# A change to a kernel

A Trainium2 kernel in Tile. Each change is traced through the code before it is run; then its result is given, and at the end why.

## The inputs

From the reference program:

~~~python
D_MODEL = 1024
BATCH = 1
SEQ = 256
DEPTH = 2
HEAD_DIM = 64
N_RET_HEADS = 6
N_ATTN_HEADS = 6
N_GMLP_GROUPS = 4
GMLP_GROUP_DIM = 64
RET_WIDTH = N_RET_HEADS * HEAD_DIM
ATTN_WIDTH = N_ATTN_HEADS * HEAD_DIM
GMLP_WIDTH = N_GMLP_GROUPS * GMLP_GROUP_DIM
MIX_WIDTH = RET_WIDTH + ATTN_WIDTH + GMLP_WIDTH
IN_PROJ_WIDTH = 4 * RET_WIDTH + 3 * ATTN_WIDTH + 2 * GMLP_WIDTH
RET_CHUNK = 128
GMLP_CHUNK = 128
DILATED_PATTERNS = ((128, 1), (512, 4), (2048, 16))
ROPE_THETA = 10000.0
FFN_HIDDEN = ((8 * D_MODEL + 3 * 256 - 1) // (3 * 256)) * 256
EPS = 1e-6
DEPTH_2 = 1
GRID_W = 64
CTX_LEN = 256
SSD_EXPAND = 2
D_INNER = SSD_EXPAND * D_MODEL
SSD_HEADDIM = 64
SSD_HEADS = D_INNER // SSD_HEADDIM
SSD_GROUPS = 4
SSD_STATE = 128
SSD_CONV = 5
SSD_CHUNK = 128
D_BC = SSD_GROUPS * SSD_STATE
D_XBC = D_INNER + 2 * D_BC
POOL_WINDOWS = (2, 4, 8, 16)
POOL_WIDTH = D_MODEL
POOL_GROUPS = len(POOL_WINDOWS)
POOL_GROUP_DIM = POOL_WIDTH // POOL_GROUPS
MOE_GROUPS = 4
def setup_inputs(seed=0):
    out = dict(first_inputs(seed))
    for name, value in second_inputs(seed + 1).items():
        if name != "x":
            out[name + "_2"] = value
    return out
def setup_inputs(seed=0):
    import zlib
    import numpy as np
    out = dict(_drawn_inputs(seed))
    spreads = {}
    factors = {'ctx_2': 8.0,
     'c_ctx_2': 8.0,
     'b_gate_2': 6.802,
     'conv_b_2': 57.187,
     'd_skip_2': 64.0,
     'ssd_norm_g_2': 5.235,
     'ln2_b_2': 2.971,
     'b_router_group_2': 20.561,
     'b_router_expert_2': 8.0}
    for name, (base, spread) in spreads.items():
        noise = np.random.default_rng([zlib.crc32(name.encode()), seed]).standard_normal(out[name].shape)
        drawn = base * np.exp(spread * noise) if base else spread * noise
        out[name] = __import__('jax').numpy.asarray(drawn.astype(out[name].dtype))
    for name, factor in factors.items():
        out[name] = (out[name] * factor).astype(out[name].dtype)
    return out
~~~

## The kernel

This version passes the check below. Parts that the changes do not touch are left out, as marked.

~~~python
import math
from contextlib import ExitStack
import numpy as np
import concourse.bass as bass
import concourse.tile as tile
from concourse import mybir
F32 = mybir.dt.float32
F32R = mybir.dt.float32r
I32 = mybir.dt.int32
AF = mybir.ActivationFunctionType
OP = mybir.AluOpType
AX = mybir.AxisListType
# ... lines 13 to 26 left out
RING = 5
NSPL = 4
# ... lines 29 to 49 left out
RING_C = 0
NM = 11
RING_A = 5
RING_B = 2
YPRE = (2.0, 1.0, 0.6, 0.2)
BR_X = (3, 4)
# ... lines 56 to 70 left out
V_N = 288
# ... lines 72 to 76 left out
C_ID = 544
# ... lines 78 to 85 left out
def consts():
# ... lines 87 to 110 left out
    for g, k in enumerate((2, 4, 8, 16)):
# ... lines 112 to 125 left out
def prep(inputs):
# ... lines 127 to 136 left out
    za = np.stack([np.stack([kpn(w_in[l][:, c:c + 384], 4, 384)[0] for _, c in Z_CHUNKS]) for l in range(DEPTH)])
# ... lines 138 to 184 left out
Z_INDEX = {n: i for i, (n, _) in enumerate(Z_CHUNKS)}
class Task:
    def __init__(self, gen):
        self.gen, self.due, self.after, self.done = gen, 0.0, None, False
# ... lines 189 to 198 left out
class Emit:
    def __init__(self, ctx, tc, A, out):
# ... lines 201 to 207 left out
        self.rawp = ec(tc.tile_pool(name="rawp", bufs=RING))
        self.smp = ec(tc.tile_pool(name="smp", bufs=22))
        self.mp = ec(tc.tile_pool(name="mp", bufs=NM))
        self.pa = ec(tc.tile_pool(name="pa", bufs=4, space=PSUM))
# ... lines 212 to 215 left out
        self.pr = ec(tc.tile_pool(name="pr", bufs=1))
        self.mw = ec(tc.tile_pool(name="mw", bufs=1))
        self.ar = ec(tc.tile_pool(name="ar", bufs=NA4))
        self.hip = ec(tc.tile_pool(name="hip", bufs=NSPL))
        self.lop = ec(tc.tile_pool(name="lop", bufs=NSPL))
# ... lines 221 to 225 left out
        self.fx = fx = [pr.tile([P, n], F32, name=f"fx{i}") for i, n in enumerate((C_ID, V_N + 256, 512, 512))]
        self.cst, self.vec, self.csr = fx[0], fx[1][:, :V_N], fx[1][:, V_N:]
        self.cs, self.cwt, self.ones = fx[2][:, :256], fx[2][:, 256:384], fx[2][:, 384:]
        self.csil, self.modT, self.mcol = fx[3][:, :256], fx[3][:, 256:288], fx[3][:, 288:320]
        self.cs, self.csr = (v.rearrange("p (t i j k) -> p t i j k", t=2, i=2, j=2) for v in (self.cs, self.csr))
        self.cwt = self.cwt.rearrange("p (t h) -> p t h", t=2)
        self.csil = self.csil.rearrange("p (k c) -> p k c", k=8)
        self.modT = self.modT.rearrange("p (i j t) -> p i j t", i=2, j=4)
        nc.sync.dma_start(self.cp, A["cst"][:, C_ID:])
        for n in range(2):
            for t in range(2):
                nc.sync.dma_start(self.x[t][:, n * 512:(n + 1) * 512], A["x"][:, t, n * 512:(n + 1) * 512])
            if n == 0:
                nc.sync.dma_start(self.vec, A["vec"])
        self.neg_half = per.tile([P, 16], F32, name="neg_half")
        nc.vector.memset(self.neg_half, -0.5)
        nc.scalar.activation(self.small(1), self.neg_half[:, :1], AF.Tanh)
        nc.vector.memset(self.ones, 1.0)
        self.rsm = pr.tile([P, R_N], F32, name="rsm")
        self.vr = pr.tile([P, 288], F32, name="vr")
        self.pos = pr.tile([P, 2], I32, name="pos")
        nc.scalar.dma_start(self.pos, A["pos"])
        nc.scalar.dma_start(self.cst[:, C_INV:], A["cst"][:, C_INV:C_ID])
        self.st_dram = self.dram.tile([P, 2, 16, P], F32, name="st_dram")
        self.sr_dram = self.dram.tile([2, 4, 4, 8, P], F32, name="sr_dram")
        self.sg_dram = self.dram.tile([4, 32, 8, P], F32, name="sg_dram")
        self.md_dram = self.dram.tile([2, 8, P], F32, name="md_dram")
    def spawn(self, gen):
        t = Task(gen)
        self.tasks.append(t)
        self.step(t)
        return t
    def step(self, t):
        old, self.busy = self.busy, True
        r = next(t.gen, self)
        self.busy = old
        if r is self:
            t.done = True
            self.tasks.remove(t)
        elif isinstance(r, Task):
            t.after, t.due = r, 0.0
        else:
            t.after, t.due = None, self.clk + r
    def ready(self, t):
        return self.clk >= t.due and (t.after is None or t.after.done)
    def poll(self):
        if self.busy:
            return
        for t in list(self.tasks):
            if not t.done and self.ready(t):
                self.step(t)
    def join(self, t):
        while not t.done:
            due = [x for x in self.tasks if x.after is None or x.after.done]
            x = min(due, key=lambda x: x.due)
            self.clk = max(self.clk, x.due)
            self.step(x)
    def mm(self, out, l, r, start=True, stop=True, cost=1.0):
        self.nc.tensor.matmul(out, l, r, start=start, stop=stop)
        n = 1
        for v in out.shape[1:]:
            n *= v
        self.clk += cost * max(n, 64) * (1 if r.dtype == F32R else 4) / 2400.0
    def tr(self, out, src, ident=None):
        self.nc.tensor.transpose(out, src, self.ident if ident is None else ident)
        self.clk += 0.21
    def mm3(self, ps, lh, ll, rh, rl, first, last):
        self.mm(ps, lh, rh, first, False)
        self.mm(ps, lh, rl, False, False)
        self.mm(ps, ll, rh, False, last)
        self.poll()
    def start_plan(self, plan):
        self.plan = plan
        self.start_experts()
        self.il = self.live = self.isp = self.half_i = self.nsp = 0
        self.iu = 0
        self.ready_halves, self.pending_lo = [], []
        self.loaded = {}
        self.pump_loads()
    def pump_loads(self):
        while self.il < len(self.plan) and self.live < RING:
            kind, key, src, n = self.plan[self.il]
            raw = self.rawp.tile([P, 2048], F32, tag="raw", name=f"raw_{self.il}")
            h = n // 2 if self.il == 0 else n
            for o in range(0, n, h):
                self.nc.sync.dma_start(raw[:, o:o + h], src[:, o:o + h])
# ... lines 312 to 318 stand in the diff
        self.pump_loads()
        limit += self.nsp
        while self.pending_lo:
            lo, src, hi, eng = self.pending_lo.pop(0)
            eng.tensor_tensor(lo, src, hi.bitcast(F32), op=OP.subtract)
        while self.nsp < min(NSPL, limit):
            while self.isp < len(self.plan) and self.plan[self.isp][0] == "raw":
                self.isp += 1
            if self.isp >= len(self.plan) or self.isp not in self.loaded:
                break
            kind, key, src, n = self.plan[self.isp]
            raw = self.loaded[self.isp]
            h = n // 2
            self.n += 1
            hi = self.hip.tile([P, 1024], F32R, tag="hi", name=f"hi_{self.n}")[:, :h]
            lo = self.lop.tile([P, 1024], F32R, tag="lo", name=f"lo_{self.n}")[:, :h]
            s = raw[:, self.half_i * h:(self.half_i + 1) * h]
            if key[0] == "vo":
                sv = s.rearrange("p (k n) -> p k n", n=512)
                g = self.gate_row[:, key[1] * 512:(key[1] + 1) * 512]
                self.nc.gpsimd.tensor_tensor(sv, sv, g[:, None, :].to_broadcast([P, 2, 512]), op=OP.mult)
            self.nc.scalar.activation(hi, s, AF.Copy)
            self.pending_lo.append((lo, s, hi, self.nc.gpsimd if (key[0], self.half_i) in POOL_LO else self.nc.vector))
            self.ready_halves.append((key, self.half_i, hi, lo))
            self.nsp += 1
            self.half_i += 1
            if self.half_i == 2:
                self.half_i = 0
                del self.loaded[self.isp]
                self.isp += 1
                self.live -= 1
                self.pump_loads()
    def half(self, key, i):
        self.pump()
        if any(p[2] is self.ready_halves[0][2] for p in self.pending_lo):
            self.pump()
        k, j, hi, lo = self.ready_halves.pop(0)
        assert (k, j) == (key, i), (k, j, key, i)
        return hi, lo
    def done(self, n=1):
        self.nsp -= n
    def raw(self, key):
        while self.plan[self.iu][1] != key:
            assert self.plan[self.iu][0] != "raw", (self.plan[self.iu][1], key)
            self.iu += 1
        if self.iu not in self.loaded:
            self.pump_loads()
        t = self.loaded.pop(self.iu)
        self.iu += 1
        return t
    def raw_done(self):
        self.live -= 1
        self.pump_loads()
    def ps(self, pool):
        self.n += 1
        return pool.tile([P, 512], F32, tag=pool.name, name=f"{pool.name}{self.n}_{self.ph}")
    def pA(self):
        return self.ps(self.pa)
    def pB(self):
        return self.ps(self.pb)
    def pT(self):
        return self.ps(self.pt)
    def a4(self, name, dt=F32):
        self.n += 1
        return self.ar.tile([P, 1024], dt, tag="a4", name=f"{name}_{self.n}")
    def b4(self, name):
        self.n += 1
        return self.ar2.tile([P, 1024], F32, tag="b4", name=f"{name}_{self.n}")
    def m(self, n=512, dt=F32):
        self.n += 1
        return self.mp.tile([P, 512], dt, tag="m", name=f"m_{self.n}")[:, :n]
    def small(self, a, b=None):
        self.n += 1
        v = self.smp.tile([P, 16], F32, tag="sm", name=f"sm_{self.n}")[:, :a * (b or 1)]
        return v if b is None else v.rearrange("p (a b) -> p a b", b=b)
    def quarter(self, name, dt=F32R):
        return self.a4(name, dt).rearrange("p (k s) -> p k s", k=4)
    def pair(self, name):
        return Pair([self.quarter(name + "h"), self.quarter(name + "h")],
                    [self.quarter(name + "l"), self.quarter(name + "l")])
    def split(self, src, hi, lo):
        self.nc.scalar.activation(hi, src, AF.Copy)
        self.nc.vector.tensor_tensor(lo, src, hi.bitcast(F32), op=OP.subtract)
# ... lines 402 to 412 left out
        self.nc.scalar.activation(self.m(), src[t][n], AF.Square, accum_out=ss[:, t, n:n + 1])
# ... lines 414 to 440 left out
    def columns(self, ps, key, i, xs):
        hi, lo = self.half(key, i)
        n = len(xs)
        for k, (xh, xl) in enumerate(xs):
# ... lines 445 to 459 left out
    def transpose_scaled(self, src, X, gcol, k0=0, k1=8, dst0=None):
        d = k0 if dst0 is None else dst0
# ... lines 462 to 468 left out
        def w(key, src, n=2048):
            p.append(("w", key, src, n))
        def r(key, src, n=2048):
# ... lines 472 to 562 left out
    def post_add(self, ps, g, ss, sx=None):
# ... lines 564 to 568 left out
        for n in range(2):
# ... lines 570 to 575 left out
            if sx is not None:
# ... lines 577 to 597 left out
    def z_scales(self, ss=None):
        nc = self.nc
        if ss is None:
# ... lines 601 to 627 left out
    def group_norm(self, dst, src, t, ng, wait, first=0.0):
# ... lines 629 to 633 left out
        nc.vector.tensor_reduce(m, src, axis=AX.X, op=OP.add)
# ... lines 635 to 670 left out
        py = None
# ... lines 672 to 722 left out
        py = None
# ... lines 724 to 770 left out
    def layer(self, l):
# ... lines 772 to 851 left out
        po = [[None] * 2 for _ in range(2)]
# ... lines 853 to 856 left out
        if l == 0:
            while self.cxs is None:
# ... lines 859 to 866 left out
        if tc is not None:
# ... lines 868 to 878 left out
        pf = [[self.pA() for _ in range(2)] for _ in range(2)]
# ... lines 880 to 921 left out
    def start(self):
# ... lines 923 to 925 left out
        for i, _ in enumerate(steps):
# ... lines 927 to 939 left out
        def late():
# ... lines 941 to 953 left out
        self.spawn(late())
# ... lines 955 to 1082 left out
    def conv_rest(self, b, ct, dst=None, wait=YC):
# ... lines 1084 to 1093 left out
        nc.vector.scalar_tensor_tensor(acc if dst is None else dst, u, 1.0, acc, op0=OP.add, op1=OP.mult)
# ... lines 1095 to 1104 left out
    def ctx_prep(self):
# ... lines 1106 to 1124 left out
        while self.cdt is None:
# ... lines 1126 to 1147 left out
    def ctx_rows(self):
        nc = self.nc
        while sum(self.cn.values()) < 20:
# ... lines 1151 to 1193 left out
    def ssd_prep(self, pd):
# ... lines 1195 to 1226 left out
        for c in range(2):
            for d, mk in enumerate((C_UF, C_UB)):
# ... lines 1229 to 1246 left out
    def ssd(self, g, tx):
# ... lines 1248 to 1259 left out
        while self.cn[g] < 4:
# ... lines 1261 to 1327 left out
        py = self.pA()
# ... lines 1329 to 1347 left out
        py = self.pA()
# ... lines 1349 to 1356 left out
        while not self.tz[g].done:
# ... lines 1358 to 1363 left out
    def mix(self):
# ... lines 1365 to 1455 left out
                    self.scaled_split(ps, ya, 4 * g + k, V_NG + 4 * g + k)
                    yield 1.0
            s1 = self.small(2)
            nc.vector.tensor_reduce(s1, self.ss, axis=AX.X, op=OP.add)
            self.rstd(s1, s1, 1.0 / 2048.0, EPS2, 2)
            dg = m(S)
            for t in range(2):
                nc.vector.tensor_scalar(dg[:, t * P:(t + 1) * P], self.ident, s1[:, t:t + 1], None, op0=OP.mult)
            yield 6.0
            ps = self.pT()
            self.mm(ps[:, :S], self.ones, dg)
            self.R = m(S)
            nc.scalar.activation(self.R, ps[:, :S], AF.Copy)
        def gate(j):
            self.ph = "gate"
            if j % 4 == 0:
                for v in (sga, pb):
                    v.append(self.b4("sp").rearrange("p (k s) -> p k s", k=4))
            sl = [sga[j // 4][:, j % 4, :], pb[j // 4][:, j % 4, :]]
            for g in range(2):
                pg = self.pB()[:, :S]
                self.columns(pg, ("vg", j), g, xs8)
                b = V_BG + 8 * g + j
                nc.scalar.activation(sl[g], pg, AF.Tanh, scale=0.5, bias=self.vec[:, b:b + 1])
        def pool_unit():
            self.join(self.tp)
            self.yp = self.pair("yp")
            for i in range(2):
                w = self.half("vpw", i)
                pool_out(2 * i, w)
                pool_out(2 * i + 1, w)
                self.done()
        def pool_back(u):
            for i in range(2):
                jj = 2 * u + i
                pr = self.pB()[:, :S]
                self.columns(pr, ("vbb", u), i, [(self.yp.h(k), self.yp.l(k)) for k in range(8)])
                d = pb[jj // 4][:, jj % 4, :]
                nc.vector.scalar_tensor_tensor(d, d, 1.0, pr, op0=OP.add, op1=OP.mult)
        for k, u in MIX_ORDER:
            if k in "ugwb":
                {"u": u_unit, "g": gate, "w": lambda u: pool_unit(), "b": pool_back}[k](u)
                if k == "u" and u == 3:
                    self.tp = self.spawn(pool_steps())
                if (k, u) == ROW_AT:
                    self.gate_row = self.b4("gm1")
                    self.mod_row(self.gate_row, 0)
                    tc = self.spawn(self.expert_columns())
                continue
            if k == "d":
                tdt = self.spawn(self.ssd_prep(self.dt_raw(xs8, "vdt")))
                continue
            if k == "z":
                z_unit(u)
                continue
            self.ph = "bc" if u >= 8 else "xs"
            if u < 8 and u % 2 == 0:
                self.xs[u // 2] = self.a4("xs").rearrange("p (t d) -> p t d", t=2)
            xbc(u)
            if u < 8 and u % 2:
                g = u // 2
                deps = [tdt] + [tx[4 * g + i] for i in range(4)] + [tx[16 + g], tx[20 + g]]
                self.tssd[g] = self.spawn(self.ssd(g, deps))
                if g == 3:
                    ty = self.spawn(ya_steps())
        self.join(ty)
        self.join(tc)
        self.ph = "br"
        mx = self.pair("mx")
        ax, po = {}, [[self.pA() for _ in range(2)] for _ in range(2)]
        for t in range(2):
            for n in range(2):
                xv = self.x[t][:, n * 512:(n + 1) * 512]
                hi, lo = ax[t, n] = self.m(dt=F32R), self.m(dt=F32R)
                nc.scalar.activation(hi, xv, AF.Copy, scale=ALPHA)
                nc.vector.scalar_tensor_tensor(lo, xv, ALPHA, hi.bitcast(F32), op0=OP.mult, op1=OP.subtract)
        for j in range(8):
            if j == 1:
                for t in range(2):
                    for n in range(2):
# ... lines 1536 to 1542 stand in the diff
            for i in range(2):
                hi, lo = self.half(("vba", j), i)
                for k in range(8):
                    kk = 8 * i + k
                    c = slice(k * P, (k + 1) * P)
                    self.mm3(pr, hi[:, c], lo[:, c], ya.h(kk), ya.l(kk), kk == 0, kk == 15)
                self.done()
            s, b = sga[j // 4][:, j % 4, :], pb[j // 4][:, j % 4, :]
            nc.vector.scalar_tensor_tensor(s, s, 1.0, self.R, op0=OP.add, op1=OP.mult)
            nc.vector.tensor_tensor(s, s, pr, op=OP.mult)
            nc.vector.tensor_tensor(s, s, b, op=OP.add)
            nc.scalar.activation(mx.h(j), s, AF.Copy, scale=0.5)
            nc.vector.scalar_tensor_tensor(mx.l(j), s, 0.5, mx.h(j).bitcast(F32), op0=OP.mult, op1=OP.subtract)
        self.ph = "wout"
        self.prefetch(RING_A - len(BR_A))
        for n in range(2):
            self.natural(mx, [po[0][n], po[1][n]], ("vo", n, 0), 512, 0, False, False)
        w = [self.half(("vo", n, 1), i) for n in range(2) for i in range(2)]
        self.pre_start()
        tp = []
        for t in range(2):
            sl = slice(t * P, (t + 1) * P)
            for n in range(2):
                for k in range(4):
                    hi, lo = w[2 * n + k // 2]
                    c = slice((k % 2) * 512, (k % 2 + 1) * 512)
                    self.mm3(po[t][n], mx.h(4 + k)[:, sl], mx.l(4 + k)[:, sl], hi[:, c], lo[:, c], False, k == 3)
            tp.append(self.spawn(self.pre(po, t)))
        self.done(4)
        self.prefetch(RING_C + NSPL)
        self.ph = "pre"
        for t in tp:
            self.join(t)
        self.pre_end()
    def expert_columns(self):
        nc, vr = self.nc, self.vr
        b, g = self.mcol[:, 8:16], self.mcol[:, 16:24]
        gb = self.rsm[:, R_ALOG:R_ALOG + 16]
        self.G2, self.B2 = gb[:, 0:8], gb[:, 8:16]
        nc.vector.tensor_tensor(self.B2, self.vec[:, V_LB:V_LB + 8], g, op=OP.mult)
        nc.vector.tensor_tensor(self.B2, self.B2, b, op=OP.add)
        nc.vector.tensor_tensor(self.G2, self.vec[:, V_LG:V_LG + 8], g, op=OP.mult)
        v3 = vr.rearrange("p (k e) -> p k e", e=36)
        tmp, s2 = self.m(288).rearrange("p (k e) -> p k e", e=36), self.m(72)
        nc.vector.tensor_tensor(tmp, v3, self.B2[:, :, None].to_broadcast([P, 8, 36]), op=OP.mult)
        nc.vector.tensor_tensor(v3, v3, self.G2[:, :, None].to_broadcast([P, 8, 36]), op=OP.mult)
        for i, v in enumerate((tmp, v3)):
            nc.vector.tensor_reduce(s2[:, 36 * i:36 * i + 36], v.rearrange("p k e -> p e k"), axis=AX.X, op=OP.add)
        yield 3.0
        pt = self.pT()
        self.mm(pt[:, :72], self.ones, s2)
        b = self.rsm[:, R_BR:R_BR + 36]
        nc.vector.tensor_tensor(b, b, pt[:, :36], op=OP.add)
        self.wsum = self.rsm[:, R_DTB:R_DTB + 36]
        nc.vector.tensor_copy(self.wsum, pt[:, 36:72])
        r = self.m(3 * P, F32R)
        self.idr, self.sbr, self.onr = (r[:, i * P:(i + 1) * P] for i in range(3))
        for d, v in ((self.idr, self.ident), (self.sbr, self.cst[:, C_SB:C_SB + P]), (self.onr, self.ones)):
            nc.scalar.activation(d, v, AF.Copy)
    def stats_begin(self, src):
        st = self.small(2, 6)
        self.nc.vector.bn_stats(st[:, 0, :], src)
        return st
    def stats_end(self, st, src, neg=True):
        nc = self.nc
        mv, nm = self.small(2), self.small(1)
        nc.vector.bn_stats(st[:, 1, :], src)
        nc.vector.bn_aggr(mv, st)
        m, r = mv[:, 0:1], mv[:, 1:2]
        nc.vector.tensor_scalar(r, r, EPS2, None, op0=OP.add)
        if neg:
            nc.vector.tensor_scalar(m, m, -1.0, None, op0=OP.mult)
        nc.gpsimd.tensor_tensor(r, r, self.neg_half[:, 0:1], op=OP.pow)
        if not neg:
            return m, r
        nc.gpsimd.tensor_tensor(nm, m, r, op=OP.mult)
        return nm, r
    def pre_start(self):
        m, small = self.m, self.small
        self.yT = [m().rearrange("p (k s) -> p k s", k=2) for _ in range(4)]
        self.nh, self.nl = ([self.a4(n, F32R) for _ in range(2)] for n in ("yh", "yl"))
# ... lines 1624 to 1637 left out
    def pre(self, po, t):
# ... lines 1639 to 1668 left out
        if t == 0:
            while 1 not in self.sc:
# ... lines 1671 to 1680 left out
        if t == 0:
            self.xg0 = self.slots_input()
            self.pg = [self.pA() for _ in range(4)]
        for k in range(8):
            kb = slice(k * P, (k + 1) * P)
            o = self.pg[k // 2][:, k % 2 * S:(k % 2 + 1) * S]
            for y in (self.nh, self.nl):
                self.mm(o, y[t][:, kb], self.Q0[:, t], t == 0 and y is self.nh and k % 2 == 0, t == 1 and y is self.nl and k % 2 == 1)
# ... lines 1689 to 1691 left out
    def route(self, t, ps, r):
# ... lines 1693 to 1701 left out
        o = [g4(x[:, t]) for x in self.o]
        stt(self.el[:, t], ps[:, 4:36], r, rb[:, 4:36], op0=OP.mult, op1=OP.add)
        stt(gl, ps[:, 0:4], r, rb[:, 0:4], op0=OP.mult, op1=OP.add)
        group = [lambda: red(gmx, gl, axis=AX.X, op=OP.max),
                 lambda: tt(cg, gl, gmx.to_broadcast([P, 4]), op=OP.is_equal),
                 lambda: stt(cg, cg, -64.0, self.io8[:, 0:4], op0=OP.mult, op1=OP.add),
                 lambda: red(bg, cg, axis=AX.X, op=OP.min),
                 lambda: tt(og, cg, bg.to_broadcast([P, 4]), op=OP.is_equal)]
        for i, v in enumerate((self.v0[:, t], self.v1[:, t])):
            for f in (lambda: red(v, el, axis=AX.X, op=OP.max),
                      lambda: tt(c, el, b8(v), op=OP.is_equal),
                      lambda: stt(c, c, -64.0, self.io8[:, None, :].to_broadcast([P, 4, 8]), op0=OP.mult, op1=OP.add),
                      lambda: red(b, c, axis=AX.X, op=OP.min),
                      lambda: tt(o[i], c, b8(b), op=OP.is_equal)):
                f()
                if group:
                    group.pop(0)()
            if i == 0:
                stt(el, o[0], -3e38, el, op0=OP.mult, op1=OP.add)
                yield YPRE[3] if t == 0 else 0.0
        tt(c, o[0], o[1], op=OP.add)
        tt(g4(self.asg[:, t]), c, b8(og), op=OP.mult)
        nc.vector.tensor_scalar(self.posm[:, t], self.asg[:, t].bitcast(F32), -1e6, 1e6, op0=OP.mult, op1=OP.add)
    def pre_end(self):
        nc, o = self.nc, self.o
        tt, stt, red = nc.vector.tensor_tensor, nc.vector.scalar_tensor_tensor, nc.vector.tensor_reduce
        self.first = self.Q0, self.xg0
        self.prefetch(RING_B - RING_C)
        ge, pg, w1, w2, d8 = self.small(2, 4), self.small(2), self.small(2), self.small(2), self.small(2, 4)
        tt(ge, self.gl, self.gmx.to_broadcast([P, 2, 4]), op=OP.subtract)
        nc.scalar.activation(ge, ge, AF.Exp)
        tt(d8, self.v1, self.v0, op=OP.subtract)
        tt(d8, d8, self.og, op=OP.mult)
        red(w2, d8, axis=AX.X, op=OP.add)
        nc.scalar.activation(w2, w2, AF.Exp)
        red(pg, ge, axis=AX.X, op=OP.add)
        nc.vector.tensor_scalar(w1, w2, 1.0, None, op0=OP.add)
        tt(w1, w1, pg, op=OP.mult)
        nc.vector.reciprocal(w1, w1)
        tt(w2, w2, w1, op=OP.mult)
        for oi, w in zip(o, (w1, w2)):
            ww = self.small(2, 4)
            tt(ww, self.og, w[:, :, None].to_broadcast([P, 2, 4]), op=OP.mult)
            o8 = oi.rearrange("p t (g e) -> p (t g) e", e=8)
            tt(o8, o8, ww.rearrange("p t g -> p (t g)")[:, :, None].to_broadcast([P, 8, 8]), op=OP.mult)
        tt(self.G, o[0], o[1], op=OP.add)
        mx = self.small(1)
        red(mx, self.pn[:, 0:32], axis=AX.X, op=OP.max)
        nc.vector.tensor_copy(self.mxc, mx)
    def row(self, i):
        ps = self.pT()
        for k in range(4):
            self.nc.tensor.matmul(ps[:, k * P:(k + 1) * P], self.ident[:, i + k:i + k + 1].to_broadcast([P, P]), self.rows,
                                  start=True, stop=True)
        return ps
    def stream(self):
        stt = self.nc.vector.scalar_tensor_tensor
        for n in range(2):
            g, b = self.row(4 * n), self.row(8 + 4 * n)
            for x in self.x:
                v = x[:, n * 512:(n + 1) * 512]
                stt(v, v, ALPHA, g, op0=OP.mult, op1=OP.mult)
                stt(v, b, ALPHA, v, op0=OP.mult, op1=OP.add)
    def slots(self, q, ts=(0, 1), Q=None):
        if Q is None:
            Q = self.m(dt=F32R).rearrange("p (t s) -> p t s", t=2)
        for t in ts:
            self.nc.vector.tensor_tensor(Q[:, t].rearrange("p (e s) -> p e s", e=4), self.io64[:, None, :].to_broadcast([P, 4, 64]),
                                         self.posm[:, t, 4 * q:4 * q + 4, None].to_broadcast([P, 4, 64]), op=OP.is_equal)
        return Q
    def gather(self, Q):
        xg = self.slots_input()
        for k0 in range(0, 8, 2):
            ps = self.pT()
            for k in range(2):
                kb = slice((k0 + k) * P, (k0 + k + 1) * P)
                for i, (y, t) in enumerate(((self.nh, 0), (self.nl, 0), (self.nh, 1), (self.nl, 1))):
                    self.nc.tensor.matmul(ps[:, k * S:(k + 1) * S], y[t][:, kb], Q[:, t], start=i == 0, stop=i == 3)
            for k in range(2):
                self.channels(xg(k0 + k), ps[:, k * S:(k + 1) * S], k0 + k)
# ... lines 1782 to 1788 stand in the diff
        self.im = 0
        self.moe_q, self.tail = [], []
    def prefetch(self, n=1, blocks=None):
        for _ in range(n):
            nm, e, hf = self.moe_plan[self.im]
            self.im += 1
            self.moe_q.append(self.fetch(self.A[nm][e, hf], blocks))
    def weights(self):
        if not self.moe_q:
            self.prefetch()
# ... lines 1799 to 1810 stand in the diff
            return [w[:, k * 512:(k + 1) * 512] for k in range(4)]
        r = []
        for i, (pool, tag) in enumerate(pools):
            w = pool.tile([P, 1024], F32, tag=tag, name=f"w_{self.n}_{i}")
            parts = [(w, src[:, i * 1024:(i + 1) * 1024])]
            if self.im >= len(self.moe_plan) - 1 and i == 1 and len(self.tail) < 4:
                self.tail += [(w[:, o:o + 512], src[:, 1024 + o:1536 + o]) for o in (0, 512)]
                parts = [self.tail[j] for j in (0, 2, 1, 3)] if len(self.tail) == 4 else []
            for d, s in parts:
                self.nc.sync.dma_start(d, s)
            r += [w[:, :512], w[:, 512:]]
        return r
    def slots_input(self):
        t = [self.b4("xg").rearrange("p (k s) -> p k s", k=4) for _ in range(2)]
        return lambda k: t[k // 4][:, k % 4, :]
    def channels(self, dst, src, k):
        g, b = self.G2[:, k:k + 1], self.B2[:, k:k + 1]
        if k // 2 % 2:
            self.nc.vector.tensor_scalar(dst, src, g, b, op0=OP.mult, op1=OP.add)
        else:
            self.nc.scalar.activation(dst, src, AF.Identity, scale=g, bias=b)
    def moe(self):
        nc, A, m = self.nc, self.A, self.m
        self.ph = "moe"
        G = self.G
        def scatter(QT, ye):
            for t in range(2):
                for n in range(2):
                    py = self.pA()
                    sl = slice(n * 512, (n + 1) * 512)
                    for i in range(2):
                        nc.tensor.matmul(py, QT[:, t * P:(t + 1) * P], ye[n][i], start=i == 0, stop=i == 1)
                    nc.vector.tensor_tensor(self.x[t][:, sl], self.x[t][:, sl], py, op=OP.add)
        late = None
        for q in range(8):
            if q == 0:
                Q, xg = self.first
            else:
                Q = self.slots(q)
                xg = self.gather(Q)
            for pr in range(2):
                e0 = 4 * q + 2 * pr
                qs = slice(pr * P, (pr + 1) * P)
                QT = m(S, F32R)
                pq = self.pT()
                for t in range(2):
                    nc.tensor.transpose(pq[:, t * P:(t + 1) * P], Q[:, t, qs].bitcast(F32), self.ident)
                nc.scalar.activation(QT, pq[:, :S], AF.Copy)
                pgs = self.pT()
                for t in range(2):
                    nc.tensor.matmul(pgs[:, 0:2], Q[:, t, qs].bitcast(F32), G[:, t, e0:e0 + 2], start=t == 0, stop=t == 1)
                gs = self.small(1)
                for i in range(2):
                    nc.scalar.activation(gs[64 * i:64 * i + 64], pgs[64 * i:64 * i + 64, i:i + 1], AF.Copy)
                pg, pu = self.pB(), self.pB()
                for hf in range(2):
                    for nm, pp in (("weg", pg), ("weu", pu)):
                        w = [self.weights() for i in range(2)]
                        for k in range(4):
                            kk = 4 * hf + k
                            for i in range(2):
                                nc.tensor.matmul(pp[64 * i:64 * i + 64, :], xg(kk)[:, pr * P + 64 * i:pr * P + 64 * i + 64],
                                                 w[i][k], start=kk == 0, stop=kk == 7)
                wd = [[self.weights() for i in range(2)] for n in range(2)]
                last = e0 == NE - 2
                if last:
                    rows = self.fetch(A["rows"][6:8, :].rearrange("a d -> (a d)").partition_broadcast(P))
# ... lines 1878 to 1885 stand in the diff
                fT = m()
                nc.scalar.activation(fT, pt, AF.Copy)
                if last:
                    po = [[self.pA() for n in range(2)] for t in range(2)]
                    for t in range(2):
                        for n in range(2):
                            nc.tensor.matmul(po[t][n], self.ident, self.x[t][:, n * 512:(n + 1) * 512], start=True, stop=False)
                if e0 == 0:
# ... lines 1894 to 1900 stand in the diff
                        pd[n] = self.pB() if last else self.pA()
                    for k in ks:
                        for i in range(2):
                            nc.tensor.matmul(pd[n][64 * i:64 * i + 64, :], fT[:, k * P + 64 * i:k * P + 64 * i + 64],
                                             wd[n][i][k], start=k == 0, stop=k == 3)
                for n in range(2):
                    down(n, range(2, 4) if last and n else range(4))
                    yg = m()
                    for c in (slice(0, 256), slice(256, 512)) if last and n else (slice(0, 512),):
                        nc.vector.tensor_tensor(yg[:, c], pd[n][:, c], self.gm[:, n * 512:(n + 1) * 512][:, c], op=OP.mult)
                    if not (last and n):
                        yh, yl = m(dt=F32R), m(dt=F32R)
                        self.split(yg, yh, yl)
                        ye.append((yh, yl))
                    if last:
                        if n == 0:
                            down(1, range(2))
                        for t in range(2):
                            q = QT[:, t * P:(t + 1) * P]
                            if n:
                                for c in (slice(0, 256), slice(256, 512)):
                                    nc.tensor.matmul(po[t][n][:, c], q.bitcast(F32), yg[:, c], start=False, stop=c.start > 0)
                            else:
                                for i, r in enumerate((yh, yl)):
                                    nc.tensor.matmul(po[t][n], q, r, start=False, stop=i == 1)
                late = (QT, ye)
        with self.tc.manual_schedule():
            self.finish(po, rows)
        n = nc.values_load(self.mxc[0:1, 0:1], min_val=0, max_val=S)
        with self.tc.If(n > CAP):
            for t in range(2):
                for n_ in range(2):
                    nc.vector.tensor_copy(self.x[t][:, n_ * 512:(n_ + 1) * 512], po[t][n_])
            self.overflow(n, 1)
            self.finish(self.x_halves(), rows)
    def finish(self, src, rows):
        nc, mr = self.nc, []
        for st, s in zip([self.stats_begin(src[t][0]) for t in range(2)], src):
            mr.append(self.stats_end(st, s[1], False))
        o, nm = {(1, 0): self.m()}, self.small(1)
        for t, n in ((0, 0), (0, 1), (1, 0), (1, 1)):
            if (t, n) == (1, 0):
                continue
            o[t, n] = self.m()
            m_, r = mr[t]
            nc.vector.scalar_tensor_tensor(o[t, n], src[t][n], m_, rows[n], op0=OP.subtract, op1=OP.mult)
            if (t, n) == (0, 0):
                nc.vector.scalar_tensor_tensor(nm, mr[1][0], -1.0, mr[1][1], op0=OP.mult, op1=OP.mult)
                nc.scalar.activation(o[1, 0], src[1][0], AF.Identity, scale=mr[1][1], bias=nm)
                for i, op in ((0, OP.mult), (2, OP.add)):
                    nc.gpsimd.tensor_tensor(o[1, 0], o[1, 0], rows[i], op=op)
            nc.vector.scalar_tensor_tensor(o[t, n], o[t, n], r, rows[2 + n], op0=OP.mult, op1=OP.add)
        for t, n in ((0, 0), (0, 1), (1, 0), (1, 1)):
            nc.sync.dma_start(self.out[t * P:(t + 1) * P, n * 512:(n + 1) * 512], o[t, n])
    def overflow(self, n, r):
        nc, A, tc, m = self.nc, self.A, self.tc, self.m
        nh, nl, G, posm = self.nh, self.nl, self.G, self.posm
        io = self.io64
        def weight(nm, e, i, k):
            w = m()
            nc.sync.dma_start(w, A[nm][bass.ds(e, 1), i].rearrange("a p n -> p (a n)")[:, k * 512:(k + 1) * 512])
            return w
        ev = self.mw.tile([P, 1], F32, name=f"ev{r}")
        nc.vector.memset(ev, -1.0)
        with tc.For_i(0, NE, 1) as e:
            nc.vector.tensor_scalar(ev, ev, 1.0, None, op0=OP.add)
            o32 = m(32)
            for c in range(4):
                nc.vector.tensor_scalar(o32[:, 8 * c:8 * c + 8], self.io8, 8.0 * c, ev,
                                        op0=OP.add, op1=OP.is_equal)
            pc, gc = self.small(2), self.small(2)
            Q = m(P).rearrange("p (t s) -> p t s", t=2)
            for t in range(2):
                for src, dst in ((posm, pc), (G, gc)):
                    tmp = m(32)
                    nc.vector.tensor_tensor(tmp, src[:, t], o32, op=OP.mult)
                    nc.vector.tensor_reduce(dst[:, t:t + 1], tmp, axis=AX.X, op=OP.add)
                nc.vector.tensor_scalar(Q[:, t], io, float(CAP * r), pc[:, t:t + 1], op0=OP.add, op1=OP.is_equal)
            xg = self.slots_input()
            ps = self.pT()
            for k in range(8):
                kb = slice(k * P, (k + 1) * P)
                for i, (hx, t) in enumerate(((nh, 0), (nl, 0), (nh, 1), (nl, 1))):
# ... lines 1984 to 1986 left out
            QT = m(S)
# ... lines 1988 to 2048 left out
~~~

## The check

Each version is built for the chip and then run in the instruction-level simulator with its race detector on. The run must end, and the outputs must be finite and agree with the reference within bounds. A version can fail by a data race, a semaphore race, a deadlock, NaN or inf, wrong values, a read of memory that it has not written, or a refusal by the build. The simulator fills memory that was never written with NaN and refuses most reads of bytes that still belong to an earlier tile. Tile gives a tile its slot at its first write; tiles of one tag take their slots in the order in which the code first writes them, while other ready work may be reordered; a deadlock over slots is found when the kernel is built.

## Change 1, to the kernel above

~~~diff
--- before.py
+++ after.py
@@ -312,7 +312,7 @@
             self.loaded[self.il] = raw
             self.il += 1
             self.live += 1
-        while self.il == len(self.plan) and self.live < RING and RING_A <= self.rr < RING_A + RING:
+        while self.il == len(self.plan) and self.live < RING and RING_A < self.rr <= RING_A + RING:
             self.prefetch()
             self.live += 1
     def pump(self, limit=NSPL):
@@ -1536,7 +1536,7 @@
                         for i in range(2):
                             self.mm(po[t][n], self.idr, ax[t, n][i], i == 0, False)
             if j in BR_X:
-                self.prefetch(1, [self.m() for _ in range(4)] if j == BR_X[0] else [v[:, :512] for v in self.fx])
+                self.prefetch(1, [self.m() for _ in range(4)] if j == BR_X[0] else None)
             if j in BR_A:
                 self.prefetch()
             pr = self.pB()[:, :S]
@@ -1782,7 +1782,7 @@
         return xg
     def start_experts(self):
         a, hl = (self.ar, "a4"), ((self.hip, "hi"), (self.lop, "lo"))
-        self.ring = [(a, a)] * RING_A + [(self.rawp,)] * RING + [(a, a)] * RING_C + [hl] * NSPL + [(a, a)] * (RING_B - RING_C)
+        self.ring = [()] + [(a, a)] * RING_A + [(self.rawp,)] * RING + [(a, a)] * RING_C + [hl] * NSPL + [(a, a)] * (RING_B - RING_C)
         self.rr = 0
         self.moe_plan = [(nm, e, hf) for e0 in range(0, NE, 2)
                          for nms in (("weg", "weu"), ("wed",)) for hf in range(2) for nm in nms for e in (e0, e0 + 1)]
@@ -1799,12 +1799,15 @@
         return self.moe_q.pop(0)
     def fetch(self, src, blocks=None):
         self.n += 1
-        if blocks:
-            for i, w in enumerate(blocks):
-                self.nc.sync.dma_start(w, src[:, i * 512:(i + 1) * 512])
-            return blocks
-        pools = self.ring[self.rr % len(self.ring)]
-        self.rr += 1
+        pools = ()
+        if not blocks:
+            pools = self.ring[self.rr % len(self.ring)]
+            self.rr += 1
+        if not pools:
+            w = blocks or [v[:, :512] for v in self.fx]
+            for i in range(4):
+                self.nc.sync.dma_start(w[i], src[:, i * 512:(i + 1) * 512])
+            return w
         if len(pools) == 1:
             w = self.rawp.tile([P, 2048], F32, tag="raw", name=f"w_{self.n}")
             self.nc.sync.dma_start(w, src)
@@ -1878,8 +1881,6 @@
                 sg, f = m(), m()
                 nc.scalar.activation(sg, pg, AF.Silu)
                 nc.vector.scalar_tensor_tensor(f, sg, gs, pu, op0=OP.mult, op1=OP.mult)
-                if late is not None:
-                    scatter(*late)
                 pt = self.pT()
                 for k in range(4):
                     nc.tensor.transpose(pt[:, k * P:(k + 1) * P], f[:, k * P:(k + 1) * P], self.ident)
@@ -1894,7 +1895,10 @@
                     self.gm = self.b4("gm2")
                     for n in range(2):
                         nc.scalar.activation(self.gm[:, n * 512:(n + 1) * 512], self.row(16 + 4 * n), AF.Copy)
+                if e0 == 2:
                     self.stream()
+                if late is not None:
+                    scatter(*late)
                 ye, pd = [], {}
                 def down(n, ks):
                     if n not in pd:
~~~

### Trace

1. Hunks, in order.
 - `pump_loads`: the `rr` window for tail prefetches moves from 5..9 to 6..10.
 - `mix`, `j in BR_X`: the second prefetch passes `None` instead of the four `fx` views.
 - `start_experts`: the ring gains a leading `()` and grows from 16 to 17 entries.
 - `fetch`: an empty entry loads into `fx[i][:, :512]`, and `rr` advances for it.
 - `moe`, upper: `scatter(*late)` is removed from before the `pt` transposes. It touches pool `pa` (tag "pa", 4 bufs) and `self.x`.
 - `moe`, lower: `self.stream()` moves from `e0 == 0` to `e0 == 2`, and `scatter(*late)` comes after it, ahead of `def down`.

2. Ring positions. With RING_A=5, RING=5, RING_C=0, NSPL=4, RING_B=2 the new ring is: 0 = `()`, 1..5 = (a,a), 6..10 = rawp, 11..14 = hl, 15..16 = (a,a). Is the new window right? `RING_A < self.rr <= RING_A + RING` admits 6..10, exactly the rawp entries. `prefetch(RING_C + NSPL)` then takes 11..14 and `pre_end` takes 15..16, leaving `rr` at 17. This closes, provided that the `fx` entry is the first ring fetch. `fx` is entry 0 and `rr` starts at 0, so it is the first ring fetch whatever the values of `BR_A`; if one is below 4, the fetch comes before j == 4. The value of `BR_A` is left out.

3. `fx` reuse. Entry 0 returns at `rr` = 17, 34 and so on, so the four `fx` tiles are rewritten by DMA during the expert loop. Does a rewrite clobber live weights? The write is to the same tiles that the expert matmuls read, and Tile tracks write-after-read on a tile. The first rewrite is plan index 18, while the earlier `fx` weights are one of the first indices, whose matmuls precede it in the code. Each view is [128, 512] within widths 544, 544, 512, 512, so bounds hold. The destination is SBUF and the source is DRAM, legal for a sync DMA. Constants in `fx` were already overwritten once at j == 4 before the change. No fault here.

4. The tail of the ring. There are 16 pairs of 12 fetches, 192 in all. One of the first indices uses the `m` blocks, so a later index i has position (i-1) mod 17. Index 190: 189 mod 17 = 2, (a,a). Index 191: 3, (a,a). `rows`: 191 mod 17 = 4, (a,a). Does the split tail still complete? At index 190 `im` is 191 and at index 191 it is 192, both at least `len(self.moe_plan) - 1`. Each has an i == 1 tile, so `self.tail` reaches 4 and all four pieces are issued in the order 0, 2, 1, 3. `rows` then finds `len(self.tail) < 4` false and loads whole. This closes.

5. `stream()` at `e0 == 2`. At `e0 == 0` `late` is None, so no scatter happens before the second pair. At `e0 == 2` the code runs `self.stream()`, then `scatter(*late)` for pair 0. The scaling of `self.x` therefore still precedes the first addition. `self.rows`, which `row` reads, must stay alive one pair longer; its allocation is left out. For ordinary trips nothing else reads `self.x` between the old and the new place of the scatter.

6. A middle trip, `e0 == 16`. `scatter` takes four `py = self.pA()` tiles, each released by its vector add. Then `down` takes two `pA` tiles for `pd`, released by the `yg` multiply. At most 4 slots are needed at once and each is freed by instructions that do not wait on later `pa` tiles. No trouble.

7. The last trip, `e0 == 30`. The code between the old place and the new one contains:
 `po = [[self.pA() for n in range(2)] for t in range(2)]`
 `nc.tensor.matmul(po[t][n], self.ident, self.x[t][:, n * 512:(n + 1) * 512], start=True, stop=False)`
 Before the change the scatter of pair 28 stood ahead of this. Now it follows. So `po` copies `self.x` without the contribution of experts 28 and 29, and those additions go into `self.x` afterwards. `finish(po, rows)` reads `po`. Is that addition recovered anywhere? The later matmuls into `po` use only the last pair's `QT`, `yh`, `yl` and `yg`. It is not recovered, so the values would be wrong if the run got that far.

8. Slots on that last trip. `self.pa` has `bufs=4`. The four `po` tiles are first written by the `self.ident` matmuls, before the four `py` tiles of the moved scatter in code order on the same tag. So `po` owns all four slots when `py` asks for its first. Can a `po` slot be released before `py` needs it, if the scheduler lets other work go ahead? The accumulations into `po` depend on `fT`, `wd` and `pd`, where `pd[n] = self.pB() if last`, so they do not need `py`. `finish(po, rows)` does not need it either. That much could be hoisted past the blocked scatter.

9. The remaining readers of `po` decide it. Inside `with self.tc.If(n > CAP)`:
 `nc.vector.tensor_copy(self.x[t][:, n_ * 512:(n_ + 1) * 512], po[t][n_])`
 This reads every `po` tile, so no `po` tile is released before it. It writes the same half of `self.x[t]` that the scatter's `nc.vector.tensor_tensor(self.x[t][:, sl], self.x[t][:, sl], py, op=OP.add)` reads and writes, earlier in the code, so each copy must follow that add.

10. The cycle. The first `py` matmul needs a `pa` slot. A slot needs the release of some `po` tile. That release needs the copy in the `If`, which is scheduled as one unit. The copies need the scatter adds, and the adds need the `py` matmuls. The cycle holds for each of the four `po` tiles and does not depend on the branch being taken, since dependencies are recorded from the code. Reordering cannot break it. Before the change the four `py` tiles were written and released before `po` took its slots, so no such cycle existed.

11. Weighing. The ring change holds wherever its lines are printed. The moved scatter carries two faults on the last trip: a slot cycle in `pa`, certain on every schedule and met at build time, and the missing contribution of pair 28, which would show only in a finished run. The first is met first, so the forecast is a deadlock over PSUM slots found when the kernel is built.

Verdict before the run: it deadlocks (chance of passing: 2 in 100).

### Result

The version deadlocked.

~~~text
DeadlockException: Deadlock detected!
Tile pa2002_moe_14249 (needed by I-14250, InstMatmult from kernel.py::1845) is waiting for a slot of tag 'pa' of pool 'pa' (bufs=4); all of that tag's slots are held by pa1998_moe_14241, pa1999_moe_14242, pa2000_moe_14243, pa2001_moe_14244.
If the tiles on a line above must be live at the same time, raise bufs= for their tag or give some of them another tag.
  line 2049, in kernel: with tile.TileContext(nc) as tc:
~~~

## Trying a fix

Steps 8 to 10 found this: the holders `pa1998` to `pa2001` are the four `po` tiles, and `pa2002` is the first `py` of the moved scatter. A repair must put the scatter ahead of `po`, which also cures step 7's missing contribution.

~~~diff
--- before.py
+++ after.py
@@ -1887,4 +1887,8 @@
                 fT = m()
                 nc.scalar.activation(fT, pt, AF.Copy)
+                if e0 == 2:
+                    self.stream()
+                if late is not None:
+                    scatter(*late)
                 if last:
                     po = [[self.pA() for n in range(2)] for t in range(2)]
@@ -1896,8 +1900,4 @@
                     for n in range(2):
                         nc.scalar.activation(self.gm[:, n * 512:(n + 1) * 512], self.row(16 + 4 * n), AF.Copy)
-                if e0 == 2:
-                    self.stream()
-                if late is not None:
-                    scatter(*late)
                 ye, pd = [], {}
                 def down(n, ks):
~~~

On the last trip the four `py` tiles are now written and released before `po` takes the four `pa` slots, and `po` copies `self.x` with pair 28 included. The scatter stays after the `fT` copy, and `stream()` still precedes the first scatter. At `fT` the printed `m` tiles in use number at most ten of 11. The remaining risk is a hidden fault in left-out lines, such as the lifetime of `self.rows`; it weighs little. Chance of passing: 87 in 100.

The patched version passed the check.

The run confirms that the patched version builds and passes in the simulator; it was not run on a chip. The patch cures the slot cycle and, by code order, the missing addition. It gives up only the last trip's placement of the scatter behind the `po` copies. The try's "must put the scatter ahead of `po`" is too strong: accumulating pair 28 into `po` directly would be another way. No other printed place needs mending.

## Why change 1 failed

A slot is free for the next tile of its tag only after every access to its holder. Where every slot of the tag is held and the last reader of each holder has to follow work that needs that next tile, no order of issue exists. The slot limit is the one that the message prints; the order between reader and add comes from the code.

On a chip. The build stops while the instructions are being ordered, so no program exists and nothing reaches a chip.

The trace in hindsight. The forecast was right, by the true cause. Steps 8 to 10 decided it and hold. Recounted: 16 pairs of 12 fetches are 192, 189 mod 17 is 2, and `rows` falls on position 4.

Step 2 left `BR_A` open and step 5 the allocation of `self.rows`. The patched version keeps the new ring and `stream()` at `e0 == 2` and passes, so neither led to a fault in the simulator. The second fault, step 7's missing contribution of experts 28 and 29, was not run, since the build stopped.

To carry over. When a block that takes tiles of a tag moves past other first writes of that tag, count the slots held there on every kind of trip, special first and last trips included, and follow each holder to its last reader to see whether that reader must wait for the moved block. Check as well whether a copy between the two places, here `self.x` into `po`, now misses the moved update.
